# A change to a kernel

A Trainium2 kernel in raw Bass for eight cores. Each change is traced through the code before it is run; then its result is given, and at the end why.

## The inputs

From the reference program:

~~~python
D_MODEL = 1024
BATCH = 8
SEQ = 2048
DEPTH = 1
DEC_BATCH = 128
DEC_SEQ = 4
PAST_LEN = 16384
PAGE_SIZE = 128
D_MIX = D_MODEL
HEAD_DIM = 64
D_ATTN = D_MIX // 2
N_HEADS = D_ATTN // HEAD_DIM
N_KV_HEADS = 2
N_REP = N_HEADS // N_KV_HEADS
D_KV = N_KV_HEADS * HEAD_DIM
D_SSM = D_MIX - D_ATTN
SSM_GROUP = 16
N_SSM_GROUPS = D_SSM // SSM_GROUP
SSM_STATE = 64
WINDOW = 128
BLOCK = WINDOW
NUM_BUCKETS = 32
MAX_DISTANCE = 128
D_FF = 2816
D_IN = D_ATTN + 2 * D_KV + D_SSM
RMS_EPS = 1e-6
NEG_INF = -1e30
DT_MIN = 0.001
DT_MAX = 0.1
kernel_name = 'hymba_swa_sink_s5_macaron_step'
def setup_inputs(seed: int = 0) -> dict:
    key = jax.random.key(seed)
    ks = iter(jax.random.split(key, 40))
    f32 = jnp.float32
    def nrm(shape, scale):
        return jax.random.normal(next(ks), shape, f32) * scale
    w_buf = min(WINDOW, PAST_LEN)
    L, G, P, C = DEPTH, N_SSM_GROUPS, SSM_STATE, SSM_GROUP
    inp = {}
    inp['x_prompt'] = nrm((BATCH, SEQ, D_MODEL), 1.0)
    inp['x_sample'] = nrm((DEC_BATCH, DEC_SEQ, D_MODEL), 1.0)
    inp['cache_k'] = nrm((L, DEC_BATCH, w_buf, N_KV_HEADS, HEAD_DIM), 1.0)
    inp['cache_v'] = nrm((L, DEC_BATCH, w_buf, N_KV_HEADS, HEAD_DIM), 1.0)
    inp['state_ssm_re'] = nrm((L, DEC_BATCH, G, P), 0.3)
    inp['state_ssm_im'] = nrm((L, DEC_BATCH, G, P), 0.3)
    inp['rel_bias'] = nrm((NUM_BUCKETS, N_HEADS), 0.5)
    inp['ffn1_norm'] = 1.0 + nrm((L, D_MODEL), 0.01)
    inp['ffn1_w_gate'] = nrm((L, D_MODEL, D_FF), D_MODEL ** -0.5)
    inp['ffn1_w_up'] = nrm((L, D_MODEL, D_FF), D_MODEL ** -0.5)
    inp['ffn1_w_down'] = nrm((L, D_FF, D_MODEL), D_FF ** -0.5)
    inp['mix_norm'] = 1.0 + nrm((L, D_MODEL), 0.01)
    inp['w_in'] = nrm((L, D_MODEL, D_IN), D_MODEL ** -0.5)
    inp['sinks'] = nrm((L, N_HEADS), 0.5)
    inp['log_dt'] = jax.random.uniform(next(ks), (L, G), f32, math.log(DT_MIN), math.log(DT_MAX))
    inp['a_re'] = -0.5 + nrm((L, G, P), 0.01)
    inp['a_im'] = math.pi * jnp.arange(P, dtype=f32) + nrm((L, G, P), 0.01)
    inp['b_re'] = nrm((L, G, P, C), (2.0 * C) ** -0.5)
    inp['b_im'] = nrm((L, G, P, C), (2.0 * C) ** -0.5)
    inp['c_re'] = nrm((L, G, C, P), (2.0 * P) ** -0.5)
    inp['c_im'] = nrm((L, G, C, P), (2.0 * P) ** -0.5)
    inp['d_skip'] = nrm((L, D_SSM), 0.5)
    inp['w_glu'] = nrm((L, D_SSM, D_SSM), D_SSM ** -0.5)
    inp['b_glu'] = nrm((L, D_SSM), 0.01)
    inp['w_out'] = nrm((L, D_MIX, D_MODEL), D_MIX ** -0.5)
    inp['ffn2_norm'] = 1.0 + nrm((L, D_MODEL), 0.01)
    inp['ffn2_w_gate'] = nrm((L, D_MODEL, D_FF), D_MODEL ** -0.5)
    inp['ffn2_w_up'] = nrm((L, D_MODEL, D_FF), D_MODEL ** -0.5)
    inp['ffn2_w_down'] = nrm((L, D_FF, D_MODEL), D_FF ** -0.5)
    inp['final_norm'] = 1.0 + nrm((D_MODEL,), 0.01)
    return inp
~~~

## The kernel

This version passes the check below. Parts that the changes do not touch are left out, as marked.

~~~python
import contextlib
import numpy as np
import concourse.bass as bass
import concourse.mybir as mybir
from concourse.ap import AP as _AP
from concourse.bass_utils import run_bass_kernel_spmd
F32 = mybir.dt.float32
BF16 = mybir.dt.bfloat16
I32 = mybir.dt.int32
AF = mybir.ActivationFunctionType
ALU = mybir.AluOpType
NCORES = 8
D = 1024
KC = 8
DFF = 2816
NJ = 22
NJH = 11
# ... lines 18 to 22 left out
HALF = [[0, 1], [2, 3, 4]]
HBASE = [0, 1024]
HLEN = [1024, 1088]
HN = 256
# ... lines 27 to 30 left out
GELU_K = 1.0 / 0.044715
# ... lines 32 to 63 left out
    def add(self, name, step):
        sig = Sig(self.es.enter_context(self.nc.semaphore("s_" + name)), step)
        self.every.append(sig)
        return sig
    def dma(self, name):
        if name not in self.dmas:
            self.dmas[name] = self.add("d_" + name, 16)
        return self.dmas[name]
# ... lines 72 to 75 left out
    def matmul(self, *a, **k):
        return self
# ... lines 78 to 84 left out
    def wait_ge(self, sig, key):
        if self.counting:
            return
        v = sig.at[key]
        if self.upto.get(sig, 0) < v:
            self.upto[sig] = v
            self.e.wait_ge(sig.sem, v)
    def after(self, toks):
        for sig, key in toks:
            self.wait_ge(sig, key)
# ... lines 95 to 119 left out
class Mem:
# ... lines 121 to 129 left out
    def sb(self, name, shape, dt):
        return self.es.enter_context(self.nc.sbuf_tensor(name, list(shape), dt))
    def io(self):
# ... lines 133 to 162 left out
        self.din("cst_eye", [128, 32])
        self.din("x0", [128, 16, 2, 16])
# ... lines 165 to 170 stand in the diff
        self.xT = sb("xT_s", [128, KC * NT], F32)
        self.hA = sb("hA_s", [128, KC * 1024], BF16)
        self.hB = sb("hB_s", [128, KC * 1088], BF16)
        self.aT = sb("aT_s", [128, NJH * 1088], BF16)
        self.wf = [sb("wf%d" % i, [128, 2048], BF16) for i in range(3)]
# ... lines 176 to 181 stand in the diff
        self.phi2 = sb("phi2_s", [128, 16], I32)
        self.L4 = sb("L4_s", [128, 2, 16], F32)
        self.x0 = sb("x0_s", [128, 16, 2, 16], F32)
        self.XbS = sb("XbS_s", [128, 16, 2, 16], BF16)
        self.stp = sb("stp_s", [128, 16, 2], F32)
        self.stW = sb("stW_s", [128, 16, 2], F32)
# ... lines 188 to 193 left out
        self.BT = sb("BT_s", [128, 2, 8, 128], BF16)
        self.ident = sb("ident_s", [128, 128], BF16)
# ... lines 196 to 203 left out
        self.rtt = sb("rt_s", [128, 1024], F32)
        self.xbx = sb("xbx_s", [128, 520], BF16)
        self.ysmp = sb("ysmp_s", [128, 4, 64], BF16)
        self.ps = [self.es.enter_context(nc.psum_tensor("ps%d" % i, [128, 512], F32))[:] for i in range(6)]
        y = self.es.enter_context(nc.psum_tensor("psy", [128, 1024], F32))
# ... lines 209 to 213 left out
        self.rt = [self.rtt[:, 0:512], self.rtt[:, 512:1024]]
# ... lines 215 to 217 left out
        self.uS = [m[:, 1088 * (i + 1):1088 * (i + 2)].rearrange("p (s n) -> p s n", s=4) for i in range(4)]
# ... lines 219 to 224 left out
        self.a3 = self.aT[:, :].rearrange("p (j t) -> p j t", j=NJH)
# ... lines 226 to 233 left out
        for half in range(2):
# ... lines 235 to 239 left out
            self.Tb.append(v2(wf[:, 2048:2560]))
# ... lines 241 to 248 stand in the diff
        self.jota = S[:, 0:256].bitcast(I32)
# ... lines 250 to 292 left out
    def xpart(self, ap, ti, k0, nk, o=0, n=None):
# ... lines 294 to 296 left out
    def xs(self, kc, ti, o=0, n=None):
# ... lines 298 to 310 left out
def xtok(S, st, kc, ti, o=0):
# ... lines 312 to 314 left out
def sqtok(S, gi, kc, ti, o=0):
    return (S.sqd if gi == 0 and ti < 2 and kc % 2 else S.sqa), (gi, kc, ti, o)
class Plan:
    def __init__(self, S, pace):
        self.S = S
        self.pace = pace
        self.steps = []
        self.bank = [[] for _ in range(8)]
        self.sg = [[], []]
        self.rt = [[], []]
        self.hfree = [[], []]
# ... lines 326 to 329 left out
        for f, half in ((0, 0), (0, 1), (1, 0), (1, 1)):
# ... lines 331 to 338 left out
        self.slot_no = 0
        self.ycount = 0
        self.mixed_end = None
        self.h_done = None
# ... lines 343 to 348 stand in the diff
    def wload(self, after=()):
# ... lines 350 to 369 left out
    def load_x(self, ti, k0, nk, after=()):
        self.add('x', ti, k0, nk, list(after))
        return self.S.dma("x%d%d" % (ti, k0)), 0
    def square(self, gi, kc, ti, eng='act', o=0, n=None):
# ... lines 374 to 378 left out
        for _ in self.norm_fin(gi, ti, bank):
            pass
    def norm_fin(self, gi, ti, bank, o=0, n=None):
        S = self.S
# ... lines 383 to 385 left out
        self.bank[bank] = [(S.ln, (gi, ti, o))]
# ... lines 387 to 392 left out
        for ti in HALF[1]:
# ... lines 394 to 396 left out
        for i, ti in enumerate(HALF[1]):
            yield from self.norm_fin(0, ti, 6 + i % 2)
    def final_gen(self, half):
        for i, ti in enumerate(HALF[half]):
            yield None
            yield from self.final_tile(ti, 6 + i % 2)
    def final_tile(self, ti, bank, o=0, n=None):
# ... lines 404 to 411 left out
    def ffn(self, f, half, pre=None, last=False):
        S = self.S
        tiles = HALF[half]
# ... lines 415 to 478 left out
    def down(self, f, half, h, c, ti, wt, b, o=0, n=None):
# ... lines 480 to 483 left out
        self.bank[b] = [(self.S.res, key)]
# ... lines 485 to 488 left out
        for k, (ti, o, n) in enumerate(((2, 0, 384), (3, 0, 384), (4, 0, 192), (4, 192, 128))):
# ... lines 490 to 506 left out
        S = self.S
# ... lines 508 to 555 left out
    def mixed(self, half, main):
        inp = Stream(self.inproj(half), 2.5)
# ... lines 558 to 563 stand in the diff
        for st, h, us in main:
            self.slot_no += 1
# ... lines 566 to 571 stand in the diff
                    att.drain()
                    self.no_y = False
                elif stage == ('g', 1):
                    while not ssm.done:
                        self.slot_no += 1
# ... lines 577 to 581 left out
            if stage == ('g', 0):
                if not inp.done:
                    if n == 10:
                        inp.drain()
                    else:
# ... lines 587 to 592 stand in the diff
                ssm.rate = 0.4
                ssm.pump(us, cap=3.0)
# ... lines 595 to 602 left out
        S = self.S
# ... lines 604 to 617 left out
        S = self.S
# ... lines 619 to 626 left out
        self.hfree[1] = [(S.dma('tabo%d' % i), it) for i, it in ((0, 6), (1, 7), (2, 5))]
        self.tabs_out = list(self.hfree[1])
    def inproj(self, half):
        S = self.S
        tiles = HALF[half]
# ... lines 632 to 638 left out
        for i, ti in enumerate(tiles[:2]):
# ... lines 640 to 643 left out
        for _ in gs[0]:
# ... lines 645 to 659 left out
        for i, ti in enumerate(tiles):
            if i == 1:
                for g in gs[1:]:
                    for _ in g:
                        pass
# ... lines 665 to 670 stand in the diff
        for ti in tiles:
            group('k', 0, ti, S.kev)
            yield 1.75 * TT[ti][1] / 512.0
        for blk in (range(8) if half == 0 else range(8, 17)):
            b = bk[cnt % len(bk)]
# ... lines 676 to 684 left out
        self.hfree[half] = [t_last]
# ... lines 686 to 688 left out
        S = self.S
# ... lines 690 to 723 left out
    def tick(self):
        if self.slot_no != self.post_slot:
            self.post_slot = self.slot_no
            self.step_post()
# ... lines 728 to 747 stand in the diff
            for pl in range(4):
                xb[(4 * kt + pl) % 6] = [(S.y, (half, kt, 'x'))]
            yield from self.gelu(half, kt)
        def chain(pr):
# ... lines 752 to 769 left out
            self.add('chain', half, pr, 7, xb[pr % 6])
# ... lines 771 to 800 stand in the diff
                while self.no_y:
                    yield None
                    self.tick()
                self.post.append(y_gen(pr // 4))
                self.post_slot = self.slot_no
        while self.post:
            yield None
            self.tick()
# ... lines 809 to 814 left out
    def gelu(self, half, kt):
        S = self.S
        self.add('gelu', half, kt, 0, self.rt[0] + self.rt[1])
# ... lines 818 to 820 left out
        yield
# ... lines 822 to 845 stand in the diff
        if half == 1:
            self.add('s_put')
            yield from self.sample_attention()
# ... lines 849 to 852 left out
        for ti in tiles:
# ... lines 854 to 862 left out
        self.hfree[half] = gfree + self.hfree[half] + ([(S.satt, 0)] if half == 1 else [])
# ... lines 864 to 892 left out
        for i, ti in enumerate(tiles):
# ... lines 894 to 902 left out
        S = self.S
# ... lines 904 to 919 left out
        self.bank[5] = [(S.sden, 0)]
        yield None
        self.add('s_att')
        self.rt[0] = [(S.satt, 0)]
        self.bank[4] = [(S.satt, 0)]
        yield None
class Program:
# ... lines 927 to 930 left out
        self.S = Signals(self.nc, self.es)
# ... lines 932 to 956 left out
    def tensor(self, en):
        S, m, e = self.S, self.m, en.e
        ps = m.ps
        for step in self.plan.steps:
# ... lines 961 to 969 left out
            elif kind == 'pair':
# ... lines 971 to 974 left out
                for u, kc in order:
                    for key, s, (buf, t_w), g_had, u_had, _ in parts:
# ... lines 977 to 984 left out
                        mm = e.matmul(ps[b][:, :n], w4[:, u, kc, :], m.hs(kc, ti), start=kc == 0, stop=kc == KC - 1)
                        if kc == KC - 1:
                            mm.then_inc(*(S.up if u else S.gate)(key))
            elif kind == 'down':
# ... lines 989 to 993 left out
                for jj in range(NJH):
                    en.wait_ge(S.prod, (f, half, h, jj, ti))
                    mm = e.matmul(ps[b][:, :n], w3[:, jj, :], m.as_(jj, ti)[:, o:o + n], start=jj == 0, stop=jj == NJH - 1)
                mm.then_inc(*S.down(key))
            elif kind == 'proj':
# ... lines 999 to 1004 left out
                for kc in range(KC):
                    en.wait_ge(S.row, (1, ti, kc, 0))
                    mm = e.matmul(ps[b][:, :n], w[:, kc, :], m.hs(kc, ti), start=kc == 0, stop=kc == KC - 1)
                mm.then_inc(*S.proj(key))
            elif kind == 'vproj':
# ... lines 1010 to 1015 left out
                for kc in range(KC):
                    en.wait_ge(S.row, (1, BLK_TILE[blk], kc, 0))
                    mm = e.matmul(ps[b][0:n, c0:256], m.h3[half][:, kc, l0:l0 + n], m.wkv[:, kc, c0:256], start=kc == 0, stop=kc == KC - 1)
                mm.then_inc(*S.vproj(blk))
            elif kind == 'score':
                half, n, h, had, _ = a
                q0 = n * 128 + 64 * h - HBASE[half]
                ti = BLK_TILE[n]
                nk = 512 if n else 256
                en.wait_ge(S.dma('id'), 0)
# ... lines 1026 to 1032 stand in the diff
                    en.wait_ge(S.kev, (half if kb >= 8 * half else 0, 'k', 0, BLK_TILE[kb]))
                    c0 = 256 * (n - kb)
                    for g in range(2):
                        gs = slice(64 * g, 64 * g + 64)
                        mm = e.matmul(ps[2 + g][:, c0:c0 + 256], m.kT[gs, kb * 128:(kb + 1) * 128], m.q[gs, :, q0:q0 + 64],
                                      start=False, stop=True, skip_group_check=True)
                        if kb == n:
                            mm.then_inc(*S.score((n, h, g)))
            elif kind == 'pv':
                n, h, had = a
                en.after(had)
                en.wait_ge(S.setd, 'ones1')
# ... lines 1045 to 1049 left out
                for den in range(2):
                    for kb in kbs:
                        c0 = 256 * (n - kb)
                        for g in range(2):
                            gs = slice(64 * g, 64 * g + 64)
                            mm = e.matmul(ps[6 + h][gs, 256 * den:256 * den + 256], m.ones1[:, :] if den else m.vtok[:, kb, gs],
# ... lines 1056 to 1077 stand in the diff
                    for r in range(2):
                        for pl in range(4):
                            pr = 4 * kt + pl
                            mm = e.matmul(m.psY[32 * pl:32 * pl + 32, l, :], m.CpR[:, pr, l, r, :], m.Xb[half][pr % 6][:, r, 0:HN],
                                          start=l % 2 == 0 and r == 0, stop=False, skip_group_check=True)
                mm.then_inc(*S.y((half, kt, 'x')))
                for l in range(4):
                    for s in range(l + 1):
                        mm = e.matmul(m.psY[:, l, :], m.Kin[:, kt, l - s, :], m.uS[kt][:, s, 0:HN], start=False, stop=s == l, skip_group_check=True)
# ... lines 1087 to 1124 stand in the diff
                for r in range(4):
                    en.wait_ge(S.qev, (1, 'q', r, 4))
                for g in range(2):
                    gs = slice(64 * g, 64 * g + 64)
                    en.after(had[g])
                    e.matmul(ps[4 + g][:, 0:256], m.ident[:], m.BTsc[:, g].rearrange("p b r t -> p (b r t)"), start=True, stop=False)
                    for b in range(16):
                        mm = e.matmul(ps[4 + g][:, 16 * b:16 * b + 16], m.cKT[gs, b, :], m.q[gs, :, 1024 + 4 * b:1028 + 4 * b],
                                      start=False, stop=b == 15)
                    mm.then_inc(*S.ssc(('c', g)))
            elif kind == 's_sn':
                had, _ = a
# ... lines 1137 to 1143 left out
            elif kind == 's_pv':
                o_had, d_had, _ = a
# ... lines 1146 to 1150 left out
                for g in range(2):
# ... lines 1152 to 1156 left out
                    mm = e.matmul(ps[5][gs, 0:256], m.ones1[:, :], m.pT[g][:, 0:256], start=False, stop=True)
                mm.then_inc(*S.ssv(0))
            elif kind == 'glu':
                half, ti, had, _ = a
# ... lines 1161 to 1206 left out
    def scalar(self, en):
        S, m, e = self.S, self.m, en.e
        ps = m.ps
        for step in self.plan.steps:
# ... lines 1211 to 1235 left out
            elif kind == 'proj':
                key, b, _ = a
# ... lines 1238 to 1240 left out
                if what == 'u':
                    en.wait_ge(S.proj, key)
                    e.activation(out=m.uS[i][:, :, l0 // 4:(l0 + n) // 4], in_=ps[b][:, :n].rearrange("p (n s) -> p s n", s=4),
                                 func=AF.Copy).then_inc(*S.uev(key))
# ... lines 1245 to 1247 left out
            elif kind == 'vproj':
                half, blk, b, _ = a
# ... lines 1250 to 1255 left out
            elif kind == 'score':
                half, n, h, _, p_had = a
                nk = 512 if n else 256
                for g in range(2):
                    en.wait_ge(S.score, (n, h, g))
                    en.after(p_had)
                    e.activation(out=m.pT[2 * h + g][:, 0:nk], in_=ps[2 + g][:, 0:nk], func=AF.Exp).then_inc(*S.pexp((n, h, g)))
            elif kind == 'att':
                half, n, h, _ = a
                rt = m.rt[h][:, 0:256]
                en.wait_ge(S.den, (n, h))
                e.activation(out=rt, in_=rt, func=AF.Ln).then_inc(*S.lnd((n, h)))
                en.wait_ge(S.lnd, (n, h))
                e.activation(out=rt, in_=rt, func=AF.Exp, scale=-1.0).then_inc(*S.rden((n, h)))
            elif kind == 'gelu':
                half, kt, i, rt_had = a
                if i == 0:
                    en.wait_ge(S.y, (half, kt, 'y'))
                    en.after(rt_had)
                    e.activation(out=m.G, in_=m.psY, func=AF.Square).then_inc(*S.gsq((half, kt)))
                elif i == 1:
# ... lines 1277 to 1286 stand in the diff
                    e.activation(out=m.rtt[:, 0:256], in_=m.rtt[:, 0:256], func=AF.Tanh, scale=GELU_S).then_inc(*S.sgtanh(0))
            elif kind == 's_sc':
                _, sg_had = a
# ... lines 1290 to 1293 left out
            elif kind == 's_sn':
                _, sg_had = a
# ... lines 1296 to 1300 left out
            elif kind == 's_pv':
                rt = m.rt[0]
                en.wait_ge(S.sden, 0)
                e.activation(out=rt[:, 0:256], in_=rt[:, 0:256], func=AF.Ln).then_inc(*S.slnd(0))
                en.wait_ge(S.slnd, 0)
                e.activation(out=rt[:, 0:256], in_=rt[:, 0:256], func=AF.Exp, scale=-1.0).then_inc(*S.srden(0))
            elif kind == 'glu':
                half, ti, _, g_had = a
# ... lines 1309 to 1314 left out
            elif kind == 'setup':
                label, _ = a
# ... lines 1317 to 1363 left out
    def vector(self, en):
        S, m, e = self.S, self.m, en.e
        ps = m.ps
        mul, add, sub = ALU.mult, ALU.add, ALU.subtract
        setup = self.setup_dve(en)
        for step in self.plan.steps:
# ... lines 1370 to 1441 left out
            elif kind == 'chain':
# ... lines 1443 to 1474 left out
                elif i == 7:
                    en.wait_ge(S.ssm, (half, pr, 'c'))
                    en.after(had)
                    e.tensor_tensor(out=x[:, 0, 1:HN + 1], in0=P[:, 0, :], in1=W[:, 1, :], op=sub).then_inc(*S.ssm((half, pr, 'x')))
                    e.tensor_tensor(out=x[:, 1, 1:HN + 1], in0=P[:, 1, :], in1=W[:, 0, :], op=add).then_inc(*S.ssm((half, pr, 'y')))
                elif half == 0:
                    e.tensor_copy(out=m.stW[:, pr, :], in_=Q[:, :, HN - 1]).then_inc(*S.ssm((half, pr, 'w')))
                    en.wait_ge(S.ssm, (half, pr, 'y'))
                    e.tensor_copy(out=m.XbL[:, pr, :], in_=x[:, :, HN]).then_inc(*S.ssm((half, pr, 'l')))
                else:
                    e.tensor_tensor(out=m.stp[:, pr, 0:1], in0=P[:, 0, HN - 1:HN], in1=W[:, 1, HN - 1:HN], op=sub).then_inc(*S.ssm((half, pr, 'e')))
                    e.tensor_tensor(out=m.stp[:, pr, 1:2], in0=P[:, 1, HN - 1:HN], in1=W[:, 0, HN - 1:HN], op=add).then_inc(*S.ssm((half, pr, 'f')))
# ... lines 1487 to 1502 left out
            elif kind == 'gelu':
                half, kt, i, _ = a
                if i == 1:
                    en.wait_ge(S.gsq, (half, kt))
                    e.scalar_tensor_tensor(out=m.G, in0=m.G, scalar=GELU_K, in1=m.psY, op0=add, op1=mul).then_inc(*S.gpoly((half, kt)))
                elif i == 2:
                    p = lambda ap: ap.rearrange("p l n -> p n l")
                    en.wait_ge(S.gtanh, (half, kt))
                    if half == 1 and kt == 0:
# ... lines 1512 to 1522 stand in the diff
                L4i = m.L4[:, 1, :].unsqueeze(2).to_broadcast([128, 16, 16])
                en.after(free)
                e.tensor_tensor(out=q[0], in0=x0r, in1=L4r, op=mul).then_inc(*S.sst(0))
# ... lines 1526 to 1553 stand in the diff
                                               scalar=1.0, in1=ys[:, kt].rearrange("p l b -> p b l"), op0=add, op1=mul).then_inc(*S.sgel(kt))
            elif kind == 's_put':
                en.wait_ge(S.gel, (1, 3))
                en.wait_ge(S.sgel, 3)
                for kt in range(4):
                    e.tensor_copy(out=m.yS[kt][:, 1024:1088], in_=m.ysmp[:, kt, :]).then_inc(*S.sput(kt))
            elif kind == 's_pv':
                rt_had = a[2]
                v4 = lambda ap: ap.rearrange("p (b r t) -> p b r t", b=16, r=4)
                en.wait_ge(S.ssv, 0)
                en.wait_ge(S.setd, 'es')
# ... lines 1565 to 1567 left out
            elif kind == 's_att':
                v4 = lambda ap: ap.rearrange("p (b r t) -> p b r t", b=16, r=4)
                en.wait_ge(S.srden, 0)
                e.tensor_tensor(out=m.q[:, :, 1024:1088].rearrange("p r (b t) -> p b r t", t=4), in0=v4(ps[4][:, 0:256]),
                                in1=v4(m.rt[0][:, 0:256]), op=mul).then_inc(*S.satt(0))
# ... lines 1573 to 1579 left out
    def setup_dve(self, en):
        S, m, e = self.S, self.m, en.e
        mul, add, sub = ALU.mult, ALU.add, ALU.subtract
        at = [0]
        def done(ins, key=None):
            at[0] = at[0] + 1 if key is None else at[0]
            last[0] = (S.setd, at[0] if key is None else key)
            ins.then_inc(*S.setd(last[0][1]))
# ... lines 1588 to 1805 left out
        for kt in range(4):
# ... lines 1807 to 1810 left out
        for kt in range(4):
            stt(m.KPd[:, kt, :], m.eye, m.dsk[:, kt:kt + 1], kp[:, 4 * kt, :], mul, add)
            yield None, c
        for pl in range(4):
# ... lines 1815 to 1819 left out
    def gpsimd(self, en):
        S, m, e = self.S, self.m, en.e
        d = m.dram
        for step in self.plan.steps:
# ... lines 1824 to 1863 left out
            elif kind == 'phase_first':
                e.iota(m.jota, pattern=[[1, HN]], base=0, channel_multiplier=0).then_inc(*S.phase('j'))
                e.iota(m.j16, pattern=[[0, 16]], base=HN, channel_multiplier=0).then_inc(*S.phase('h'))
                en.wait_ge(S.phase, 'h')
                en.wait_ge(S.setd, 'phi')
                e.tensor_tensor(out=m.p16, in0=m.j16, in1=m.phi2[:], op=ALU.mult).then_inc(*S.phase('turn'))
            elif kind == 'phase':
                it, = a
                en.wait_ge(S.phase, 'j')
                en.wait_ge(S.setd, 'phi')
                if it >= 2:
                    en.wait_ge(S.sine, (it - 2, 'h'))
                e.tensor_tensor(out=m.ph[it % 2], in0=m.jota.unsqueeze(1).to_broadcast([128, 2, HN]),
                                in1=m.phi2[:, 2 * it:2 * it + 2].unsqueeze(2).to_broadcast([128, 2, HN]), op=ALU.mult).then_inc(*S.phase(it))
    def sync(self, en):
        S, m, e = self.S, self.m, en.e
        d = m.dram
        outs = []
        for step in self.plan.steps:
# ... lines 1883 to 1885 left out
            elif kind == 'x':
                ti, k0, nk, had = a
                en.after(had)
                e.dma_start(out=m.xpart(m.xT[:, :], ti, k0, nk), in_=m.xpart(d["xT"], ti, k0, nk)).then_inc(*S.dma("x%d%d" % (ti, k0))(0))
            elif kind == 'hold':
                en.after(a[0])
            elif kind == 'setup_in':
                loads = [(m.pm_in, d["ssm_pm"]), (m.msk, d["cst_m3"]), (m.eye, d["cst_eye"]), (m.dsk[:], d["dskip"]),
                         (m.bgl[:], d["bglu"]), (m.x0[:], d["x0"]), (m.cm_in, d["ssm_cm"]), (m.bcm, d["b_cm"]), (m.bpm, d["b_pm"]),
# ... lines 1895 to 1897 left out
                         (m.sk_s[64:128, :], d["sinks"][0:1, 4:8].to_broadcast([64, 4]))]
# ... lines 1899 to 1905 stand in the diff
                    en.wait_ge(S.dma('scr'), 0)
# ... lines 1907 to 1915 left out
                    e.dma_start(out=m.tabd[it], in_=m.tabout[it % 3]).then_inc(*S.dma('tabo%d' % (it % 3))(it))
# ... lines 1917 to 1922 stand in the diff
                e.dma_start(out=m.tab[half][pr % 2], in_=m.tabd[pr // 2][:, pr % 2, :, :]).then_inc(*S.dma('tab%d%d' % (half, pr % 2))(pr))
            elif kind == 'kv_out':
# ... lines 1925 to 1929 left out
                for b in range(16):
                    e.dma_start(out=d["ks"][b, 124:128, :], in_=kv[4 * b:4 * b + 4, 256:384]).then_inc(*S.dma('kvo')(2 + 2 * b))
# ... lines 1932 to 1938 stand in the diff
                en.wait_ge(S.ssm, (1, 15, 'l'))
# ... lines 1940 to 2022 left out
        x0 = np.stack([sre[16 * c:16 * c + 16], sim[16 * c:16 * c + 16]], 0)
# ... lines 2024 to 2037 left out
    ys = np.zeros((128, 4, D), np.float32)
# ... lines 2039 to 2057 left out
~~~

## The check

Each version is built for the chip and then run in the instruction-level simulator with its race detector on. The run must end, and the outputs must be finite and agree with the reference within bounds. A version can fail by a data race, a semaphore race, a deadlock, NaN or inf, wrong values, a read of memory that it has not written, or a refusal by the build. The simulator fills memory that was never written with NaN and refuses most reads of bytes that still belong to an earlier tile.

## Change 1, to the kernel above

~~~diff
--- before.py
+++ after.py
@@ -165,6 +165,8 @@
         self.dout("st_p", [128, 16, 2])
         self.dout("st_s", [128, 16, 2, 16])
         self.scr = self.nc.dram_tensor("scr_f", [8, 2, 256], F32).ap()
+        self.bzd = self.nc.dram_tensor("scr_bz", [4, 32, 4, 4, 256], BF16).ap()
+        self.ud = self.nc.dram_tensor("scr_u", [2, 4, 4, 32, 4, 272], BF16).ap()
         self.tabd = self.nc.dram_tensor("scr_tab", [8, 128, 2, 2, HN], F32).ap()
     def alloc(self):
         sb, nc = self.sb, self.nc
@@ -176,6 +178,8 @@
         self.wm = sb("wm_s", [128, 2048], BF16)
         self.mix = sb("mix_s", [128, 14080], BF16)
         self.BzR = sb("BzR_s", [128, 4, 4, 2, 2, 64], BF16)
+        self.BzU = self.BzR[:].rearrange("p a b r g q -> p (a b r g q)").rearrange("p (k l r n) -> p k l r n", k=4, l=4, r=2)
+        self.ux = sb("ux_s", [128, 4, HN], BF16)
         self.CpR = sb("CpR_s", [128, 16, 4, 2, 32], BF16)
         self.Kin = sb("Kin_s", [128, 4, 4, 128], BF16)
         self.rho4 = sb("rho4_s", [128, 16], F32)
@@ -241,8 +245,9 @@
             self.Xb.append([v2(w[:, 5120 + 520 * i:5120 + 520 * i + 520]) for i in range(5)] + [v2(self.xbx[:, :])])
             self.gt.append(w[:, 0:4096].bitcast(F32).rearrange("p (o n) -> p o n", o=4))
             self.wo_own.append([w[:, (7 - c) * HLEN[half]:(7 - c) * HLEN[half] + 1024] for c in range(2)])
-        wB = self.hB[:, 0:5120].bitcast(F32)
-        self.sq4 = [wB[:, 1024 + 256 * i:1280 + 256 * i].rearrange("p (a b) -> p a b", a=16) for i in range(4)]
+        wB = self.hB[:, 5640:7688].bitcast(F32)
+        self.sq4 = [wB[:, 256 * i:256 * i + 256].rearrange("p (a b) -> p a b", a=16) for i in range(4)]
+        self.uxs = self.hB[:, 7720:7976].rearrange("p (k l b) -> p k l b", k=4, l=4)
         self.cKT = self.hB[:, 4096:6144].rearrange("p (b n) -> p b n", n=128)
         self.cV = self.hB[:, 6144:8192].rearrange("p (b n) -> p b n", n=128)
         S = self.hB[:, :].bitcast(F32)
@@ -343,6 +348,7 @@
         self.a_done = None
         self.w_own = {}
         self.tabs_on = False
+        self.ux_had = [[], []]
         self.main()
     def add(self, *step):
         self.steps.append(step)
@@ -558,6 +564,7 @@
         ssm = Stream(self.ssm(half), 0.85)
         att = Stream(self.attention(half), 1.0)
         tail = Stream(self.mix_tail(half), 1.0)
+        samp = self.ssm_sample() if half else iter(())
         stage = None
         n = 0
         self.no_y = False
@@ -566,6 +573,8 @@
             if (st, h) != stage:
                 if stage == ('g', 0):
                     inp.drain()
+                    for _ in samp:
+                        pass
                     self.flush_post()
                     self.no_y = True
                 elif stage == ('d', 0):
@@ -587,6 +596,7 @@
                         inp.pump(us)
                 else:
                     ssm.pump(us)
+                    next(samp, None)
             elif stage == ('d', 0):
                 if us > 1.0:
                     att.pump(us)
@@ -665,6 +675,8 @@
                 bk = [4, 5, 6, 7]
             for kt in range(4):
                 t_last = group('u', kt, ti, S.uev)
+                if ti == tiles[-1]:
+                    self.add('u_out', half, kt)
                 yield 1.75 * TT[ti][1] / 512.0
         for i in range(2):
             self.add('win', half, 'q%d' % (2 + i), [t_last])
@@ -728,20 +740,27 @@
     def ssm(self, half):
         S = self.S
         free = list(self.hfree[half])
+        for j in range(2):
+            self.add('u_in', half, 0, j, self.ux_had[j])
         tab = [list(free), list(free)]
         xb = [list(free) for _ in range(6)]
+        if half == 1:
+            for i in range(1, 5):
+                xb[i] = xb[i] + [(S.sst, 5)]
         self.add('tab', half, 0, tab[0] + self.tabs_out)
         self.add('tab', half, 1, tab[1] + self.tabs_out)
         if half == 0:
             self.add('x_zero', free)
-        else:
-            yield from self.ssm_sample(free)
-        z_done = set()
-        def emit_z(k):
-            kt = k // 2
-            pls = (2 * (k % 2), 2 * (k % 2) + 1)
-            self.add('z', half, kt, pls, [self.bank[4 + pl % 2] for pl in pls])
-            z_done.update(4 * kt + pl for pl in pls)
+        z_next = 0
+        def emit_z():
+            nonlocal z_next
+            pr = z_next
+            z_next += 1
+            self.add('z', half, pr, self.bank[4 + pr % 2])
+            if pr % 2:
+                self.ux_had[pr // 2 % 2] = [(S.z, (half, pr))]
+                if pr + 3 < 16:
+                    self.add('u_in', half, pr // 4 + 1, pr // 2 % 2, self.ux_had[pr // 2 % 2])
         def y_gen(kt):
             yield
             self.add('y', half, kt, self.bank[6] + self.bank[7])
@@ -771,30 +790,30 @@
             yield 0.85
             self.add('chain', half, pr, 8, ())
             yield 0.3
-        emit_z(0)
+        emit_z()
+        emit_z()
         yield None
         self.add('wglu', half, self.wm[0] + self.wm[1])
-        zk, zslot = 1, None
+        zslot = None
         for pr in range(16):
-            if pr % 2 == 0 and pr > 0:
-                while pr not in z_done:
-                    if zslot is not None and self.slot_no > zslot:
-                        emit_z(zk)
-                        zk, zslot = zk + 1, None
-                        break
-                    yield None
-                    self.tick()
+            while z_next <= pr:
+                if zslot is not None and self.slot_no > zslot:
+                    emit_z()
+                    zslot = None
+                    break
+                yield None
+                self.tick()
             i = 0
             while xb_block(pr, self.ycount - 4 * half):
                 yield None
                 self.tick()
             for c in chain(pr):
                 i += 1
-                if pr % 2 == 1 and i == 2 and zk < 8:
+                if i == 4 and pr + 2 < 16:
                     zslot = self.slot_no
                 if zslot is not None and self.slot_no > zslot:
-                    emit_z(zk)
-                    zk, zslot = zk + 1, None
+                    emit_z()
+                    zslot = None
                 yield c
                 self.tick()
             if pr % 4 == 3:
@@ -822,24 +841,28 @@
         self.add('gelu', half, kt, 2, ())
         self.bank[6] = self.bank[7] = [(S.gel, (half, kt))]
         self.rt = [[(S.gel, (half, kt))], [(S.gel, (half, kt))]]
-    def ssm_sample(self, free):
+    def ssm_sample(self):
         S = self.S
-        self.add('s_z', [self.bank[4 + pl] for pl in range(4)])
-        yield 0.5
+        free = list(self.hfree[1])
+        self.add('us_in', free)
+        yield
         self.add('s_rot', free)
-        yield None
+        yield
+        yield
+        yield
+        self.add('s_z', self.bank[6])
+        yield
         self.add('s_add')
-        for pl in range(4):
-            self.bank[4 + pl] = [(S.supd, 2 * pl + 1)]
-        yield None
-        self.add('s_y', self.bank[6], self.rt[0])
-        yield None
+        self.bank[6] = [(S.supd, 0)]
+        yield
+        for kt in range(4):
+            self.add('s_y', kt, self.bank[7], self.rt[0])
+            yield
         self.add('s_gelu', 0)
-        yield None
+        yield
         self.add('s_gelu', 1)
-        self.bank[6] = [(S.sgel, 3)]
+        self.bank[7] = [(S.sgel, 3)]
         self.rt[0] = [(S.sgel, 3)]
-        yield 0.6
     def mix_tail(self, half):
         S = self.S
         tiles = HALF[half]
@@ -1026,7 +1049,9 @@
                 en.wait_ge(S.setd, 'tables')
                 for g in range(2):
                     en.after(had[g])
-                    e.matmul(ps[2 + g][:, 0:nk], m.ident[:], m.BT[:, 0:nk // 256, 4 * g:4 * g + 4, 64 * h:64 * h + 64], start=True, stop=False, skip_group_check=True)
+                    for c in (slice(0, 64), slice(64, 128)):
+                        e.matmul(ps[2 + g][c, 0:nk], m.ident[:, c], m.BT[:, 0:nk // 256, 4 * g:4 * g + 4, 64 * h:64 * h + 64],
+                                 start=True, stop=False, skip_group_check=True)
                 for r in range(4):
                     en.wait_ge(S.qev, (half, 'q', r, ti))
                 for kb in (n - 1, n) if n else (0,):
@@ -1056,22 +1081,20 @@
                                           m.pT[2 * h + g][:, c0:c0 + 256], start=den == 0 and kb == kbs[0], stop=kb == n, skip_group_check=True)
                 mm.then_inc(*S.pv((n, h)))
             elif kind == 'z':
-                half, kt, pls, had = a
+                half, pr, had = a
+                kt, pl = pr // 4, pr % 4
+                en.wait_ge(S.dma('bzi'), (3, 3))
+                en.wait_ge(S.dma('ux%d' % (pl // 2)), (half, kt, 3))
+                en.after(had)
+                for r in range(2):
+                    mm = e.matmul(ps[4 + pr % 2][:, HN * r:HN * r + HN], m.BzU[:, kt, pl, r, :], m.ux[:, pl, 0:HN],
+                                  start=r == 0, stop=True, skip_group_check=True)
+                mm.then_inc(*S.z((half, pr)))
+            elif kind == 'y':
+                half, kt, had = a
                 en.wait_ge(S.setd, 'kin')
                 for ti in HALF[half]:
                     en.wait_ge(S.uev, (half, 'u', kt, ti))
-                for toks in had:
-                    en.after(toks)
-                for s in range(4):
-                    for r in range(2):
-                        for pl in pls:
-                            rows = slice(32 * pl, 32 * pl + 32)
-                            mm = e.matmul(ps[4 + pl % 2][:, HN * r:HN * r + HN], m.BzR[rows, kt, s, r, :, :].rearrange("p g q -> p (g q)"),
-                                          m.uS[kt][rows, s, 0:HN], start=s == 0 and r == 0, stop=s == 3, skip_group_check=True)
-                            if s == 3 and r == 1:
-                                mm.then_inc(*S.z((half, 4 * kt + pl)))
-            elif kind == 'y':
-                half, kt, had = a
                 en.wait_ge(S.ssm, (half, 4 * kt + 3, 'l'))
                 en.after(had)
                 for l in range(4):
@@ -1087,38 +1110,34 @@
                 mm.then_inc(*S.y((half, kt, 'y')))
             elif kind == 's_z':
                 had, = a
+                en.wait_ge(S.dma('bzi'), (3, 3))
+                en.wait_ge(S.dma('uxs'), (3, 3))
+                en.after(had)
+                for kt in range(4):
+                    for pl in range(4):
+                        for r in range(2):
+                            o = 128 * kt + 32 * pl + 16 * r
+                            mm = e.matmul(ps[6][:, o:o + 16], m.BzU[:, kt, pl, r, :], m.uxs[:, kt, pl, :],
+                                          start=o == 0, stop=True, skip_group_check=True)
+                mm.then_inc(*S.sz(0))
+            elif kind == 's_y':
+                kt, had, _ = a
+                ys = ps[7][:, 0:256].rearrange("p (k l b) -> p k l b", k=4, l=4)
                 en.wait_ge(S.setd, 'kin')
-                for kt in range(4):
-                    en.wait_ge(S.uev, (1, 'u', kt, 4))
-                for toks in had:
-                    en.after(toks)
-                for kt in range(4):
-                    for r in range(2):
-                        for s in range(4):
-                            for pl in range(4):
-                                rows = slice(32 * pl, 32 * pl + 32)
-                                o = 32 * kt + 16 * r
-                                mm = e.matmul(ps[4 + pl][:, o:o + 16], m.BzR[rows, kt, s, r, :, :].rearrange("p g q -> p (g q)"),
-                                              m.uS[kt][rows, s, HN:HN + 16], start=s == 0, stop=s == 3)
-                                if s == 3 and r == 1 and kt == 3:
-                                    mm.then_inc(*S.sz(pl))
-            elif kind == 's_y':
-                had, _ = a
-                ys = ps[6][:, 0:256].rearrange("p (k l b) -> p k l b", k=4, l=4)
+                en.wait_ge(S.uev, (1, 'u', kt, 4))
                 en.wait_ge(S.sxb, 0)
                 en.after(had)
-                for kt in range(4):
-                    for l in range(4):
-                        for r in range(2):
-                            for pl in range(4):
-                                e.matmul(ys[32 * pl:32 * pl + 32, kt, l, :], m.CpR[:, 4 * kt + pl, l, r, :], m.XbS[:, 4 * kt + pl, r, :],
-                                         start=kt == 0 and l == 0 and r == 0, stop=False, skip_group_check=True)
-                for kt in range(4):
-                    for l in range(4):
-                        for s in range(l + 1):
-                            mm = e.matmul(ys[:, kt, l, :], m.Kin[:, kt, l - s, :], m.uS[kt][:, s, HN:HN + 16],
-                                          start=False, stop=s == l, skip_group_check=True)
-                mm.then_inc(*S.sy(0))
+                for l in range(4):
+                    for r in range(2):
+                        for pl in range(4):
+                            e.matmul(ys[32 * pl:32 * pl + 32, kt, l, :], m.CpR[:, 4 * kt + pl, l, r, :], m.XbS[:, 4 * kt + pl, r, :],
+                                     start=kt == 0 and l == 0 and r == 0, stop=False, skip_group_check=True)
+                for l in range(4):
+                    for s in range(l + 1):
+                        mm = e.matmul(ys[:, kt, l, :], m.Kin[:, kt, l - s, :], m.uS[kt][:, s, HN:HN + 16],
+                                      start=False, stop=s == l, skip_group_check=True)
+                if kt == 3:
+                    mm.then_inc(*S.sy(0))
             elif kind == 's_sc':
                 had, _ = a
                 en.wait_ge(S.dma('ckt'), 0)
@@ -1277,10 +1296,12 @@
                     en.wait_ge(S.gpoly, (half, kt))
                     e.activation(out=m.G, in_=m.G, func=AF.Tanh, scale=GELU_S).then_inc(*S.gtanh((half, kt)))
             elif kind == 's_y':
-                _, rt_had = a
+                kt, _, rt_had = a
+                if kt < 3:
+                    continue
                 en.wait_ge(S.sy, 0)
                 en.after(rt_had)
-                e.activation(out=m.rtt[:, 0:256], in_=ps[6][:, 0:256], func=AF.Square).then_inc(*S.sgsq(0))
+                e.activation(out=m.rtt[:, 0:256], in_=ps[7][:, 0:256], func=AF.Square).then_inc(*S.sgsq(0))
             elif kind == 's_gelu':
                 if a[0] == 0:
                     en.wait_ge(S.sgpoly, 0)
@@ -1512,11 +1533,10 @@
                         en.wait_ge(S.dma('kvo'), 33)
                     e.scalar_tensor_tensor(out=m.yS[kt][:, 0:1024].rearrange("p (n l) -> p n l", l=4), in0=p(m.G), scalar=1.0, in1=p(m.psY),
                                            op0=add, op1=mul).then_inc(*S.gel((half, kt)))
-            elif kind == 's_z':
+            elif kind == 's_rot':
+                free, = a
                 en.wait_ge(S.dma('ssm_in'), 15)
                 e.tensor_copy(out=m.XbS[:], in_=m.x0[:]).then_inc(*S.sxb(0))
-            elif kind == 's_rot':
-                free, = a
                 q = m.sq4
                 x0r, x0i = m.x0[:, :, 0, :], m.x0[:, :, 1, :]
                 L4r = m.L4[:, 0, :].unsqueeze(2).to_broadcast([128, 16, 16])
@@ -1526,28 +1546,23 @@
                 e.tensor_tensor(out=q[1], in0=x0i, in1=L4i, op=mul).then_inc(*S.sst(1))
                 e.tensor_tensor(out=q[2], in0=x0i, in1=L4r, op=mul).then_inc(*S.sst(2))
                 e.tensor_tensor(out=q[3], in0=x0r, in1=L4i, op=mul).then_inc(*S.sst(3))
+                en.wait_ge(S.sxb, 0)
+                en.wait_ge(S.sst, 3)
+                e.tensor_tensor(out=x0r, in0=q[0], in1=q[1], op=sub).then_inc(*S.sst(4))
+                e.tensor_tensor(out=x0i, in0=q[2], in1=q[3], op=add).then_inc(*S.sst(5))
             elif kind == 's_add':
-                q = m.sq4
-                en.wait_ge(S.sst, 3)
-                e.tensor_tensor(out=q[0], in0=q[0], in1=q[1], op=sub).then_inc(*S.sst(4))
-                e.tensor_tensor(out=q[2], in0=q[2], in1=q[3], op=add).then_inc(*S.sst(5))
+                zv = ps[6].rearrange("p (a r b) -> p a r b", a=16, r=2)
                 en.wait_ge(S.sst, 5)
-                en.wait_ge(S.sxb, 0)
-                xv = m.x0[:].rearrange("p (k l) r b -> p k l r b", l=4)
-                qv = [c.rearrange("p (k l) b -> p k l b", l=4) for c in q]
-                for pl in range(4):
-                    zv = ps[4 + pl][:, 0:128].rearrange("p (k r b) -> p k r b", k=4, r=2)
-                    en.wait_ge(S.sz, pl)
-                    e.tensor_tensor(out=xv[:, :, pl, 0, :], in0=zv[:, :, 0, :], in1=qv[0][:, :, pl, :], op=add).then_inc(*S.supd(2 * pl))
-                    e.tensor_tensor(out=xv[:, :, pl, 1, :], in0=zv[:, :, 1, :], in1=qv[2][:, :, pl, :], op=add).then_inc(*S.supd(2 * pl + 1))
+                en.wait_ge(S.sz, 0)
+                e.tensor_tensor(out=m.x0[:], in0=zv, in1=m.x0[:], op=add).then_inc(*S.supd(0))
             elif kind == 's_gelu':
                 g = m.rtt[:, 0:256]
                 if a[0] == 0:
                     en.wait_ge(S.sgsq, 0)
-                    e.scalar_tensor_tensor(out=g, in0=g, scalar=GELU_K, in1=ps[6][:, 0:256], op0=add, op1=mul).then_inc(*S.sgpoly(0))
+                    e.scalar_tensor_tensor(out=g, in0=g, scalar=GELU_K, in1=ps[7][:, 0:256], op0=add, op1=mul).then_inc(*S.sgpoly(0))
                 else:
                     gv = g.rearrange("p (k l b) -> p k l b", k=4, l=4)
-                    ys = ps[6][:, 0:256].rearrange("p (k l b) -> p k l b", k=4, l=4)
+                    ys = ps[7][:, 0:256].rearrange("p (k l b) -> p k l b", k=4, l=4)
                     en.wait_ge(S.sgtanh, 0)
                     for kt in range(4):
                         e.scalar_tensor_tensor(out=m.ysmp[:, kt, :].rearrange("p (b l) -> p b l", l=4), in0=gv[:, kt].rearrange("p l b -> p b l"),
@@ -1899,7 +1914,16 @@
                 for i, (dst, src) in enumerate(loads):
                     e.dma_start(out=dst, in_=src).then_inc(*S.dma('ssm_in')(i))
             elif kind == 'setup':
-                if a[0] == 'bias_dma':
+                if a[0] == 'blm_clear':
+                    en.wait_ge(S.setd, 'bz')
+                    e.dma_start(out=m.bzd.rearrange("l c k s n -> (l c) k s n"), in_=m.BzR[:].rearrange("p k s r g q -> p k s (r g q)")).then_inc(*S.dma('bzo')(0))
+                elif a[0] == 'kin_pe0':
+                    en.wait_ge(S.dma('bzo'), 0)
+                    for s in range(4):
+                        for pl in range(4):
+                            e.dma_start(out=m.BzU[32 * s:32 * s + 32, :, pl].rearrange("p k r n -> p k (r n)"),
+                                        in_=m.bzd[pl, :, :, s, :]).then_inc(*S.dma('bzi')((s, pl)))
+                elif a[0] == 'bias_dma':
                     t = m.scr.tensor
                     en.wait_ge(S.setd, 'fm1')
                     e.dma_start(out=m.scr, in_=m.fmask).then_inc(*S.dma('scr')(0))
@@ -1917,6 +1941,27 @@
             elif kind == 'turn':
                 for i, it in ((0, 6), (1, 7), (2, 5)):
                     en.wait_ge(S.dma('tabo%d' % i), it)
+            elif kind == 'u_out':
+                half, kt = a
+                n = HLEN[half] // 4
+                for ti in HALF[half]:
+                    en.wait_ge(S.uev, (half, 'u', kt, ti))
+                e.dma_start(out=m.ud[half, kt, :, :, :, 0:n].rearrange("l c s n -> (l c) s n"), in_=m.uS[kt][:, :, 0:n]).then_inc(*S.dma('uo%d' % kt)(half))
+            elif kind == 'u_in':
+                half, kt, j, had = a
+                en.wait_ge(S.dma('uo%d' % kt), half)
+                en.after(had)
+                for s in range(4):
+                    e.dma_start(out=m.ux[32 * s:32 * s + 32, 2 * j:2 * j + 2], in_=m.ud[half, kt, 2 * j:2 * j + 2, :, s, 0:HN].rearrange("l c n -> c l n")
+                                ).then_inc(*S.dma('ux%d' % j)((half, kt, s)))
+            elif kind == 'us_in':
+                had, = a
+                en.after(had)
+                for kt in range(4):
+                    en.wait_ge(S.dma('uo%d' % kt), 1)
+                    for s in range(4):
+                        e.dma_start(out=m.uxs[32 * s:32 * s + 32, kt],
+                                    in_=m.ud[1, kt, :, :, s, HN:HN + 16].rearrange("l c b -> c l b")).then_inc(*S.dma('uxs')((kt, s)))
             elif kind == 'tab':
                 half, pr, had = a
                 en.after(had)
@@ -1932,7 +1977,7 @@
                     e.dma_start(out=d["vs"][b, 124:128, :], in_=kv[4 * b:4 * b + 4, 384:512]).then_inc(*S.dma('kvo')(3 + 2 * b))
                 outs.append((S.dma('kvo'), 33))
             elif kind == 's_add':
-                en.wait_ge(S.supd, 7)
+                en.wait_ge(S.supd, 0)
                 e.dma_start(out=d["st_s"], in_=m.x0[:]).then_inc(*S.dma('st_s')(0))
                 outs.append((S.dma('st_s'), 0))
             elif kind == 'st_out':
~~~

### Trace

1. Hunks in order:
- DRAM scratch `bzd` [4,32,4,4,256] and `ud` [2,4,4,32,4,272].
- SBUF view `BzU` over `BzR`; new `ux` (2048 B per partition).
- `sq4` moves to hB 5640:7688; `uxs` sits at hB 7720:7976.
- `ux_had`; `samp` runs beside `ssm` in half 1.
- `u_out` after the last tile's u projection.
- `ssm`: `u_in`, `xb[1..4]` gain `(S.sst, 5)`, one `z` per pair.
- `ssm_sample` is rewritten on banks 6 and 7.
- `score`: the identity matmul is split in two column halves.
- Tensor `z`, `y`, `s_z`, `s_y`; scalar and vector sample steps; sync DMAs for bz, u_out, u_in, us_in; `s_add` waits `supd 0`.

2. The BzR relayout. Old weights: `BzR[32*pl+c, kt, s, r, (g q)]`, 4*4*256 = 4096 elements. `BzU` is k4 l4 r2 n128, also 4096. The store maps p to (l c), so `bzd[pl,c,kt,s,:]`. The load takes `bzd[pl,:,:,s,:]`, shape [32,4,256], into `BzU[32*s:32*s+32,:,pl]`, also [32,4,256]. So BzU[32s+c,kt,pl] = BzR[32pl+c,kt,s], the wanted transpose. Does a load overwrite rows still being stored? `en.wait_ge(S.dma('bzo'), 0)` stands before all 16 loads, and the store waits for `S.setd 'bz'`. `z` and `s_z` wait for `bzi (3,3)`, which is 16*16 = 256, the full total, so no partial count can meet it. Where the two setup labels stand in the plan is left out.

3. The u path. `uS[kt]` is [128,4,272]; `u_out` stores n = 256 (half 0) or 272 (half 1) after all `uev` waits. `u_in` moves `ud[half,kt,2j:2j+2,:,s,0:256]` as c,l,n = [32,2,256] into `ux[32s:32s+32,2j:2j+2]`. Shapes agree. A matmul with K = 128 over (s,c) replaces four with K = 32.

4. `ux` reuse by hand. Start: kt 0, j 0 and 1. After pr 1, `ux_had[0]` = z(1) and kt 1, j 0 is queued; after pr 3, kt 1, j 1; pr 9 gives kt 3, j 0; pr 11 gives kt 3, j 1; pr 13 and 15 queue none (16 < 16 is false). Half 1 starts with tokens z(0,13) and z(0,15). Can a wait for `ux0 (half,kt,3)` be met by later DMAs? They are issued only after `en.after(had)` on the z that consumed the earlier group, so each wait is for the whole of what is outstanding. This matches the Trainium skill on DMA semaphores: only the full count means all data landed.

5. Can half 1's projection overwrite `uS[kt]` while `u_out` of half 0 reads it? Half 0's y depends on the chain, on z, on `ux`, on `uo`. The u evacuation waits for `S.proj`, and some waits of that projection are left out, but it cannot safely precede the y that reads uS, so the store lies behind the same dependence.

6. PSUM in `z`: r = 0 starts columns 0:256 and r = 1 goes without start to 256:512. By the Trainium skill's PSUM page the start clears the bank's bits, so r = 1 overwrites. `s_z` starts at o == 0 only, with 32 disjoint groups up to column 512; the same rule makes each overwrite. Output offset 128kt+32pl+16r equals 32a+16r for a = 4kt+pl, which is `zv`'s layout.

7. Bank 4/5 reuse: z(pr+2) is armed at chain step 4, where the old code armed at step 2 of the odd pair, so the token the chain leaves in `self.bank` is already there. First two z: banks 4 and 5. Middle, z8: bank 4, armed by chain 6. Last, z15: bank 5, armed by chain 13.

8. Removed waits. The old `z` waited for `kin` and `uev`; `y` now takes both. z itself needs only BzU and ux, both waited for. `s_y` takes `kin` and its own `uev` from the old `s_z`, and keeps `sxb`.

9. hB in half 1. Xb[1..4] occupy 5640:7720, which sq4 (5640:7688) overlaps; uxs starts at 7720. The added `sst 5` guards the first writes at chain step 7. Could DVE reach that step before its own `s_rot`, a deadlock? Slot one emits z0, z1, then `yield None`, then `us_in`. Slot two emits part of chain 0 and then `s_rot`. Chain 1 step 7 needs more than a whole chain's cost of budget, so it should come later. If few slots remain, `for _ in samp` empties it at the end of g0.

10. `s_rot` in place: all four products read x0, then waits on `sxb` and `sst 3` precede the writes to x0r and x0i. `s_add` waits `sst 5` and `sz 0`, then adds one PSUM and one SBUF input: legal on VectorE. The st_s store waits for `supd 0`.

11. Bank 6/7 sharing. Now y(1,0) can be planned while the sample path is unfinished, and `bank[7]` is not updated between `s_y 0` and `s_gelu 1`. Would a y fall there? The sample path takes twelve resumptions, one per slot. y needs the first slot, four chains, one empty post step and then its own slot. Each z beyond the first two also costs a slot boundary. The chain costs, with 0.85 and 0.3 among them, come to about 6.3 us per chain; a 512-column pair is 16 matmuls of about 0.21 us, or 3.4 us, and rate 0.85 gives about 2.9 us per slot. Four chains then take about nine slots, so y comes near slot 12 or 13, just after the sample path ends. With wider slots y would come first and clobber bank 7. The slot length and `Stream.pump` are left out, so this stays the open risk.

12. Correction of scope to step 11: bank 6 is safe on the sample side once `self.bank[6] = [(S.supd, 0)]` is set, because y takes `bank[6] + bank[7]`; the exposure is bank 7 and `rtt`.

13. `us_in` waits `uo%d` at key 1 for every kt and `hfree[1]`, read lazily after inproj ended; `s_z` waits uxs (3,3) = 256, the total. The sync queue blocks on z tokens, but every token comes from a step earlier in the plan, so no cycle shows.

14. `score` split: outputs on partitions 0:64 and 64:128 with `ident[:, c]`, both starting; each clears its own two quadrants and writes the same values as before. Later score matmuls add on all 128 partitions.

15. SBUF growth is 2 KiB; the total cannot be formed from the printed lines.

16. Weighing: layouts, counts and reuse tokens close. The riskiest new access is `s_y` into bank 7 beside y; `self.bank[7] = [(S.sgel, 3)]` closes it only if the twelve slots finish before y is planned, which the estimate favours narrowly. If that fails, a bank 7 data race would come first. The forecast is a pass, with that reservation.

Verdict before the run: it passes the check (chance of passing: 66 in 100).

### Result

The version failed with a data race.

~~~text
PsumBankConflict: PSUM bank conflict (core 0): PE WRITE(psy) and the earlier Activation READ(psy) both use PSUM bank 7, partitions 0-31, and nothing orders them: the earlier instruction is Activation instruction #410 and engine PE is only synchronized with Activation instructions through #409.
Prior Instruction I-10775 : ACT Activation out=[dt.float32@rt_s_set:[[1024, 128], [1, 256]]] in=[dt.float32@psy_set+512:[[1024, 128], [1, 256]], 0, 1, 0] func=ActivationFunctionType.Square  update:S[s_sgsq]++1
Current Instruction I-6080 :  PE Matmult out=[dt.float32@psy_set+512:[[1024, 32], [1, 256]]] in=[dt.bfloat16@hB_s_set+5120:[[8704, 128], [1, 256]], dt.bfloat16@CpR_s_set+128:[[4096, 128], [1, 32]]] start_tensor_calc=True stop_tensor_calc=False tile_size=(128, 32) tile_position=(0, 0) 
~~~

## Trying a fix

Step 11 found this fault. The reader is `s_y`'s Square of `ps[7]` (`s_sgsq`). The writer, from hB+5120 and CpR+128, is pair 0, l = 2 of y(1,0), planned before `self.bank[7] = [(S.sgel, 3)]`. The `y` post must wait until the sample generator has recorded its tokens.

~~~diff
--- before.py
+++ after.py
@@ -566,4 +566,5 @@
         tail = Stream(self.mix_tail(half), 1.0)
         samp = self.ssm_sample() if half else iter(())
+        self.samp_live = half == 1
         stage = None
         n = 0
@@ -818,5 +819,5 @@
                 self.tick()
             if pr % 4 == 3:
-                while self.no_y:
+                while self.no_y or self.samp_live:
                     yield None
                     self.tick()
@@ -863,4 +864,5 @@
         self.add('s_gelu', 1)
         self.bank[7] = [(S.sgel, 3)]
+        self.samp_live = False
         self.rt[0] = [(S.sgel, 3)]
     def mix_tail(self, half):
~~~

No half 1 `y` is posted until the last sample step is planned, so y(1,0) takes `supd` and `sgel` 3, and its gelu takes the new `rt` token. The existing hold loop yields each slot, and `samp` is emptied when g0 ends, so planning cannot stall there. Later pairs may move into later slots; a left-out assumption about that placement, or a second race hidden behind this one, is the remaining risk. Chance of passing: 82 in 100.

The patched version passed the check.

The run confirms that the printed check passes with the hold in place; the patched version was not run on a chip. This cures the fault, since half 1's first `y` now takes `sgel` 3. The same hold covers `rtt`, so no further place needs mending. It gives up an overlap: the loop stands in `ssm`, so the chains of pair 4 onward also wait for the sample steps in the plan.

## Why change 1 failed

The deciding rule comes from the message and the PSUM page of the Trainium skill: two engines that touch one bank and quadrant must be ordered.

Before the change, `yield from self.ssm_sample(free)` stood ahead of the chains in `ssm`, so the sample tokens were recorded before any `y` of half 1 was planned.

A chip can be harmed (not run): the page gives an error and wrong reads where the two accesses meet in time, and the unordered write can also replace `ys` before its remaining readers.

The trace in hindsight. Step 11 left the place as "the open risk" and judged it by estimate: "y comes near slot 12 or 13, just after the sample path ends". Its own range already contained the failure. `ssm.pump(us)` stands before `next(samp, None)`, and the twelfth resumption is the one that sets `self.bank[7] = [(S.sgel, 3)]`. A `y` planned in slot 12 is therefore too early, as is one in slot 11, which follows `s_y` 3 in slot 10. The reported order, after the last `s_y` and before that token is set, fits exactly those two slots.

Step 16 let a timing estimate stand for a closing line. No printed token or flag tied `y_gen` to the last steps of the sample generator: `no_y` goes up only after `samp` is emptied. The forecast of a pass therefore rested on slot counts alone.

The `rtt` exposure in step 12 has the same cause. In the patched version `self.rt[0] = [(S.sgel, 3)]` is likewise set before any `y` of half 1 can be posted. The count of twelve resumptions was right.

To carry over. When two plan generators share a PSUM bank through a token that one updates only at its end, look for a flag or wait that keeps the other from taking the old token in between. A slot estimate is no such order, and within a slot the pump order decides.
